# A change to a kernel

A Trainium2 kernel in raw Bass. Each change is traced through the code before it is run; then its result is given, and at the end why.

## The inputs

From the reference program:

~~~python
D_MODEL = 1024
BATCH = 1
SEQ = 256
DEPTH = 1
N_BRANCH = 4
BRANCH_WIDTH = 512
RWKV_HEADS = 8
RWKV_HEAD_DIM = BRANCH_WIDTH // RWKV_HEADS
RWKV_DECAY_RANK = 64
RWKV_ICL_RANK = 64
RWKV_VALUE_RANK = 32
RWKV_GATE_RANK = 128
RWKV_LNX_EPS = 64e-5
HGRN_HEADS = 4
HGRN_HEAD_DIM = BRANCH_WIDTH // HGRN_HEADS
MLSTM_HEADS = 4
MLSTM_HEAD_DIM = BRANCH_WIDTH // MLSTM_HEADS
CHUNK = 64
LRU_BLOCKS = 8
LRU_BLOCK_DIM = BRANCH_WIDTH // LRU_BLOCKS
LRU_C = 8.0
CONV_WIDTH = 4
N_EXPERTS = 32
TOP_K = 4
D_EXPERT = 1024
SWIGLU_LIMIT = 7.0
SWIGLU_ALPHA = 1.702
EXPERT_BLOCK = 128
D_PLE = 256
LN_EPS = 1e-5
NORM_EPS = 1e-6
DEEPNORM_ALPHA = (2 * DEPTH) ** 0.25
DEEPNORM_BETA = (8 * DEPTH) ** -0.25
RWKV_SPLITS = (BRANCH_WIDTH, BRANCH_WIDTH, BRANCH_WIDTH, RWKV_DECAY_RANK, RWKV_ICL_RANK, RWKV_GATE_RANK)
RWKV_COLS = 3 * BRANCH_WIDTH + RWKV_DECAY_RANK + RWKV_ICL_RANK + RWKV_GATE_RANK
HGRN_COLS = 4 * BRANCH_WIDTH
MLSTM_COLS = 4 * BRANCH_WIDTH + 2 * MLSTM_HEADS
def setup_inputs(seed=0):
    out = dict(first_inputs(seed))
    for name, value in second_inputs(seed + 1).items():
        if name != "x":
            out[name + "_2"] = value
    return out
def setup_inputs(seed=0):
    import zlib
    import numpy as np
    out = dict(_drawn_inputs(seed))
    spreads = {}
    factors = {'rwkv_w2': 4.174,
     'rwkv_a0': 3.367,
     'rwkv_k_k': 3.4,
     'rwkv_k_a': 3.491,
     'rwkv_lnx_g': 4.004,
     'rwkv_lnx_b': 6.003,
     'hgrn_norm_w': 3.9,
     'mlstm_conv_b': 5.312,
     'mlstm_i_bias': 200.0,
     'mlstm_norm_w': 3.444,
     'lru_bx': 22.247,
     'lru_ba': 37.956,
     'router_b': 2.779,
     'expert_b_gu': 8.0,
     'expert_b_down': 6.397,
     'ln2_b': 2.947,
     'norm_g_2': 3.534,
     'b_ada_2': 8.0,
     'pool_scale_2': 2.982}
    for name, (base, spread) in spreads.items():
        noise = np.random.default_rng([zlib.crc32(name.encode()), seed]).standard_normal(out[name].shape)
        drawn = base * np.exp(spread * noise) if base else spread * noise
        out[name] = jnp.asarray(drawn.astype(out[name].dtype))
    for name, factor in factors.items():
        out[name] = (out[name] * factor).astype(out[name].dtype)
    return out
~~~

## The kernel

This version passes the check below. Parts that the changes do not touch are left out, as marked.

~~~python
import numpy as np
import concourse.bass as bass
from concourse import mybir
from contextlib import ExitStack
F32 = mybir.dt.float32
I32 = mybir.dt.int32
ALU = mybir.AluOpType
ACT = mybir.ActivationFunctionType
AX = mybir.AxisListType
P = 128
T = 256
TT = T // P
D = 1024
KD = D // P
W = 512
KW = W // P
CH = 64
# ... lines 18 to 22 left out
CAP = 64
GU = 2 * D
HEADS = 8
UNUSED = ("hgrn_lower_bounds",)
GROUPS = 3
CONST = {}
def _place():
    at = 0
    for name, n in (("ident", 128), ("headsum", 128), ("level", 7 * 128), ("strict64", 128), ("upper64", 128),
                    ("upper", 128), ("strict", 128), ("ones", 256), ("flip", 128), ("slot", 64), ("reset64", 256),
# ... lines 33 to 37 left out
BKT = 384
def constants():
# ... lines 40 to 45 left out
    put("headsum", s // CH == t // CH)
    put("level", np.concatenate([(s // (2 * h) == t // (2 * h)) & (s % (2 * h) < h) & (t % (2 * h) >= h)
                                 for h in (1, 2, 4, 8, 16, 32, 64)], 1))
    put("strict64", (s // CH == t // CH) & (s < t))
    put("upper64", (s // CH == t // CH) & (s <= t))
# ... lines 51 to 53 left out
    put("flip", s + t == P - 1)
    put("slot", np.arange(64)[None, :])
    put("reset64", (np.arange(256) % CH != 0)[None, :])
# ... lines 57 to 59 left out
def bias_tables():
    n = 255 - np.arange(BKT)
# ... lines 62 to 66 left out
    mask = np.zeros((24, BKT), np.float32)
# ... lines 68 to 87 left out
QKV = [f"{c}{g}" for g in range(GROUPS) for c in "QKV"]
UNITS2 = QKV + ["Z", "U", "ZP", "g2a 0", "g2a 1", "Wb2a", "g2p 0", "g2p 1", "Wb2p", "out2 0", "out2 1"]
COL2 = {n: i * W for i, n in enumerate(QKV + ["Z", "U", "ZP", "g2a 0", "g2a 1", "g2p 0", "g2p 1"])}
PROJ = (["D xr 0", "D xr 1", "D gate 0", "D gate 1", "C q 0", "C q 1", "C k 0", "C k 1", "C if",
# ... lines 92 to 94 left out
        + [f"{n} {i}" for n in QKV for i in range(2)] + ["L 0 0", "L 0 1", "L 0 2"]
        + [x for h in range(HEADS) for x in
            ([f"L {h + 1} {i}" for i in range(3)] if h < 7 else []) + [f"{('Z', 'U', 'ZP', 'g2a')[h // 2]} {h % 2}"]]
         + ["g2a 2", "g2a 3"] + [f"g2p {i}" for i in range(4)])
SMALL = ([f"x {i}" for i in range(4)] + ["vectors"]
         + ["D gx 0", "D gx 1", "D ga 0", "D ga 1"]
         + ["C row 0", "C row 1", "C col"] + [f"C S {h}" for h in range(4)]
         + ["C num 0", "C num 1", "C den", "C yT 0", "C yT 1"]
# ... lines 103 to 110 left out
         + [f"A {n}{l} {i}" for l in range(1, 6) for n in ("X", "D", "DT") if (n, l) != ("D", 5) for i in range(4)]
# ... lines 112 to 114 left out
         + ["A S 0", "A U 1 0", "A U 1 1", "A S 1", "A U 2 0", "A U 2 1", "A S 2", "A U 3 0", "A U 3 1"]
# ... lines 116 to 118 left out
         + ["bias", "ada rows 4", "ada rows 5", "ada 4", "ada 5", "gate8"] + [f"x1 {i}" for i in range(4)] + ["gateB 0", "gateB 1"]
         + ["logits", "pT", "ple 0", "ple 1", "gateT", "rank", "ple 2", "ple 3"] + [f"pp {i}" for i in range(4)]
         + [f"h {i}" for i in range(4)]
         + [f"{n} {h}" + s_ for h in range(HEADS) for n, s_ in (("T", " 0"), ("T", " 1"), ("T", " 2"), ("O", ""))]
# ... lines 123 to 132 left out
def proj_no(name):
    return PROJ.index(name)
def small_no(name):
    return SMALL.index(name)
def build(nc, ins, consts, outs):
    stack = ExitStack()
    with stack:
# ... lines 140 to 146 stand in the diff
                signals[name] = stack.enter_context(nc.semaphore(name.replace(" ", "_")))
            return signals[name]
        def room(at, *shape):
            n = int(np.prod(shape))
            v = arena[:, at:at + n]
            if len(shape) == 2:
                v = v.rearrange("p (a b) -> p a b", b=shape[1])
            if len(shape) == 3:
                v = v.rearrange("p (a b c) -> p a b c", b=shape[1], c=shape[2])
            return v
        def over(v, n):
            return v.unsqueeze(len(v.shape)).to_broadcast(list(v.shape) + [n])
        def along(v, n):
            return v.unsqueeze(1).to_broadcast([v.shape[0], n, v.shape[1]])
# ... lines 161 to 176 left out
        def c(name, lo=0, hi=None):
            a, n = CONST[name]
            return CO[:, a + lo:a + (n if hi is None else hi)]
        def pv(name, lo=0, hi=None):
            a, n = VEC[name]
            return PV[:, a + lo:a + (n if hi is None else hi)]
# ... lines 183 to 241 left out
        X = room(at, 16, P); WU = room(at, TT, W); Ut = room(at + 1024, TT, W); at += 2048
# ... lines 243 to 245 left out
        Ysum = room(sl[2], TT * 8, CH)
        Ysq = room(sl[3], TT * 8, CH)
# ... lines 248 to 285 left out
        acc_bank = proj_bank
# ... lines 287 to 293 left out
        HOT = room(at, BKT)[0:32]; at += BKT
# ... lines 295 to 297 left out
        BM = room(at, BKT)[0:24]; at += BKT
        TAB = room(at, BKT)[0:24]; at += BKT
# ... lines 300 to 302 left out
        mod_a = room(at + 36, 8); den = room(at + 44, 2, 4); nmax = room(at + 52, 2, 4)
# ... lines 304 to 310 left out
        for g in range(GROUPS):
# ... lines 312 to 316 left out
        HK = room(at, 24, T); at += 24 * T
        PB = [room(at, 1152), room(at + 1152, 1152)]; at += 2304
        PTr = room(at, 1152); at += 1152
        attn = room(at, TT, W); at += 1024
# ... lines 321 to 338 left out
        def unit_source(name):
# ... lines 340 to 342 left out
            for n, b in enumerate("ABCD"):
# ... lines 344 to 373 left out
        def unit2_used(name):
# ... lines 375 to 378 left out
            if name.startswith("g2"):
                return sig("proj_full"), proj_no(f"{name[:-1]}{2 * int(name[-1]) + 1}") + 1
            return sig("proj_full"), proj_no(f"{name} 1") + 1
        def expert_unit(e, u):
            if u < 4:
                src = ins["expert_w_gu"][0, bass.ds(e, 1), u * 2 * P:(u + 1) * 2 * P, :]
                return src.rearrange("e (k p) n -> p (e k) n", p=P), (2, GU)
            src = ins["expert_w_down"][0, bass.ds(e, 1), (u - 4) * 4 * P:(u - 3) * 4 * P, :]
# ... lines 387 to 390 left out
        def unit_used(name):
# ... lines 392 to 401 left out
            if name in ("C if", "A x"):
                return sig("proj_full"), proj_no(name) + 1
            if name.startswith("G"):
                return sig("proj_full"), proj_no(f"{name[:-1]}{2 * int(name[-1]) + 1}") + 1
            return sig("proj_full"), proj_no(f"{name} 1") + 1
        block = stack.enter_context(nc.Block())
        @block.sync
        def _(sp):
            sp.dma_start(XTOK, ins["x"][0].rearrange("(j p) d -> p j d", p=P)).then_inc(sig("x_loaded"), 16)
            for n, name in enumerate(UNITS):
# ... lines 412 to 429 left out
                    else:
                        sp.wait_ge(sig("y_full"), i)
                    sp.dma_start(expert_room(u), expert_unit(i % EXPERTS, u)[0]).then_inc(sig(f"expert_in_{u}"), 16)
            sp.wait_ge(sig("experts_done"), 1)
            for n, name in enumerate(UNITS2):
                if n >= 3:
# ... lines 436 to 442 stand in the diff
                sp.wait_ge(sig("final"), j + 1)
                sp.dma_start(outs[0][0, j * P:(j + 1) * P, :], x3[:, j, :]).then_inc(sig("stored"), 16)
            sp.wait_ge(sig("stored"), 16 * TT)
        @block.gpsimd
        def _(pool):
            pool.dma_start(ifb[0:4, 0:1], ins["mlstm_i_bias"].rearrange("a b -> b a")).then_inc(sig("ifb_loaded"), 16)
# ... lines 449 to 460 left out
            for n, (lo, src) in enumerate(((0, ins["c_2"][0]), (8, ins["norm_g_2"][0]), (16, ins["b_ada_2"][0]))):
                cnt = 24 if n == 2 else 8
                pool.dma_start(PROW2[lo:lo + cnt, :], src.rearrange("(a b) -> a b", b=P)).then_inc(sig("prow2_loaded"), 16)
            for l in range(6):
# ... lines 465 to 468 left out
                else:
                    pool.wait_ge(sig("small_full"), small_no(f"A X{l - 1} 3") + 1)
                pool.tensor_tensor(NTm, NT, along(c("level", l * P, l * P + P), 16), ALU.mult).then_inc(sig("NTm_ready"), 1)
# ... lines 472 to 477 left out
            pool.dma_start(bcb, ins["ln1_b"][0].partition_broadcast(P)).then_inc(sig("ln1_loaded"), 16)
            pool.wait_ge(sig("merged"), 4)
            pool.memset(BGU, 0.0).then_inc(sig("bgu_zero"), 1)
            pool.wait_ge(sig("bgu_zero"), 1)
            for dst, src in ((RW, ins["router_w"][0].rearrange("(k p) e -> p k e", p=P)),
                             (RB, ins["router_b"][0].partition_broadcast(P)),
# ... lines 484 to 491 stand in the diff
            pool.wait_ge(sig("small_full"), small_no("O 7") + 1)
            pool.dma_start(POOLW, ins["pool_w_2"][0].rearrange("g c e -> c g e")).then_inc(sig("poolw_loaded"), 16)
            pool.dma_start(fing, ins["final_g_2"].partition_broadcast(P)).then_inc(sig("fing_loaded"), 16)
        @block.tensor
        def _(pe):
# ... lines 497 to 500 left out
            def proj(name):
                n = proj_no(name)
                if n >= 4:
                    pe.wait_ge(sig("proj_out"), n - 3)
                return proj_bank[n % 4]
# ... lines 506 to 510 left out
            def ones_channels(what, banks=(0, 1)):
                w = unit(what)
                for b in banks:
# ... lines 514 to 521 left out
                    mm.then_inc(sig("proj_full"), 1)
            def ones_tokens(what):
                w = unit(what)
                for j in range(TT):
# ... lines 526 to 528 left out
                    mm.then_inc(sig("proj_full"), 1)
# ... lines 530 to 567 left out
            mm.then_inc(sig("proj_full"), 1)
# ... lines 569 to 579 left out
            for n, r in enumerate((uC, mC)):
# ... lines 581 to 592 left out
            pe.wait_ge(sig("proj_out"), proj_no("C v 1") + 1)
# ... lines 594 to 602 left out
            ps = small("C den")
# ... lines 604 to 643 left out
            pe.wait_ge(sig("proj_out"), proj_no("B i 1") + 1)
# ... lines 645 to 657 left out
            for nm, lo, hi, wt in (("w", 0, 64, WA2), ("a", 64, 128, WA2), ("g", 0, 128, G2)):
                for i in range(2):
                    ps = small(f"A {nm} {i}")
                    for m in range(2):
                        rhs = zmix[lo:hi, 13 if nm == "g" else 12, :]
                        mm = pe.matmul(ps[:, m * T:m * T + T], wt[lo:hi, (2 * i + m) * P:(2 * i + m + 1) * P], rhs, start=True, stop=True)
# ... lines 664 to 732 left out
            for l in range(1, 6):
# ... lines 734 to 738 left out
                pe.wait_ge(sig("small_out"), small_no(f"A X{l} 3") + 1)
# ... lines 740 to 787 left out
            for i in range(4):
                j, odd = divmod(i, 2)
                ps = small(f"A Y {i}")
                for pair in range(4):
                    h = 2 * pair + odd
                    o = ps[:, pair * CH:pair * CH + CH]
                    pe.matmul(o, RbT[:, mat(j, h), :], Ut[:, j, h * CH:h * CH + CH], start=True, stop=False, skip_group_check=True)
                    mm = pe.matmul(o, RkT[:, mat(j, h), :], Vt[:, j, h * CH:h * CH + CH], start=False, stop=True, skip_group_check=True)
                    for cp in range(2):
                        ch = 2 * j + cp
                        if ch > 0:
                            mm = pe.matmul(ps[64 * cp:64 * cp + 64, pair * CH:pair * CH + CH], head(rA, h, ch * CH, ch * CH + CH),
                                           S_all[64 * odd:64 * odd + 64, ch, pair * CH:pair * CH + CH], start=False, stop=True,
# ... lines 801 to 814 left out
            pe.matmul(small("bias")[0:24, 0:BKT], RELB, HOT, start=True, stop=True).then_inc(sig("small_full"), 1)
# ... lines 816 to 874 left out
            pe.wait_ge(sig("proj_out"), proj_no("G A 3") + 1)
# ... lines 876 to 884 left out
            def scatter():
                for j in range(TT):
                    for half in range(2):
                        lo = CAP * half
                        mm = pe.matmul(acc_bank[2 * j + half][:, :], PTW[lo:lo + CAP, j * P:j * P + P], YSB[lo:lo + CAP, :],
# ... lines 890 to 893 left out
            pe.nop().then_inc(sig("ptw_full"), 1)
            pe.wait_ge(sig("total_ready"), 1)
            n_steps = pe.value_load(total[0:1, 0:1], min_val=EXPERTS, max_val=EXPERTS * T // CAP)
            with pe.Fori(0, n_steps) as i:
                pe.wait_ge(sig("xg_ready"), i + 1)
                for k in range(KD):
# ... lines 900 to 902 left out
                    for n, bank in enumerate((gate_bank, up_bank)):
# ... lines 904 to 909 left out
                for n, bank in enumerate((gate_bank, up_bank)):
# ... lines 911 to 945 left out
            def channels2(what, banks=(0, 1)):
                w = unit2(what)
                for b in banks:
                    name = f"{what} {b}" if what[:2] != "g2" else f"{what[:-1]}{int(what[-1]) * 2 + b}"
                    ps = proj(name)
                    for m in range(2):
                        for k in range(KD):
                            mm = pe.matmul(ps[:, m * T:m * T + T], w[:, k, (2 * b + m) * P:(2 * b + m + 1) * P], HT[:, k, :],
                                           start=k == 0, stop=k == KD - 1)
                    mm.then_inc(sig("proj_full"), 1)
            def tokens2(what, tiles_=(0, 1)):
                w = unit2(what)
                for j in tiles_:
                    ps = proj(f"{what} {j}")
                    for k in range(KD):
                        mm = pe.matmul(ps[:, :], HT[:, k, j * P:j * P + P], w[:, k, :], start=k == 0, stop=k == KD - 1)
                    mm.then_inc(sig("proj_full"), 1)
# ... lines 963 to 979 left out
            pe.wait_ge(sig("small_out"), small_no("h 3") + 1)
            for n in QKV:
                (tokens2 if n[0] == "V" else channels2)(n)
            def scores(h):
                ho = 64 * (h % 2)
                for b, parts in enumerate((((0, 1, 0), (1, 1, 256)), ((2, 1, 0),), ((0, 0, 0), (1, 0, 128), (2, 0, 256)))):
# ... lines 986 to 1011 stand in the diff
                    pe.matmul(ps[:, CH:2 * CH], PTr[:, n * P:n * P + P], vK[n // 2][:, n % 2, h * CH:h * CH + CH], start=n == 0, stop=n == 5)
                for n in range(3):
                    mm = pe.matmul(ps[:, 0:CH], PTr[:, (6 + n) * P:(7 + n) * P], vK[n][:, 0, h * CH:h * CH + CH], start=n == 0, stop=n == 2)
                mm.then_inc(sig("small_full"), 1)
            channels2("g2a 1")
            pe.wait_ge(sig("attn_done"), 1)
            for i in range(2):
                ps = small(f"aT {i}")
                for m in range(2):
                    for j in range(TT):
                        mm = pe.transpose(ps[:, m * T + j * P:m * T + j * P + P], attn[:, j, (2 * i + m) * P:(2 * i + m + 1) * P], ident)
# ... lines 1023 to 1032 left out
            channels2("g2p 0")
            channels2("g2p 1")
# ... lines 1035 to 1045 left out
        def _(act):
            count = {}
            def do(ins_, s="act_chain"):
                count[s] = count.get(s, 0) + 1
                ins_.then_inc(sig(s), 1)
                act.wait_ge(sig(s), count[s])
            def out(name, dst, func=ACT.Copy, src=None):
                n = proj_no(name)
                act.wait_ge(sig("proj_full"), n + 1)
                ps = proj_bank[n % 4]
                v = ps[:, :] if src is None else src(ps)
                if len(dst.shape) == 3 and src is None:
                    v = ps[:, :].rearrange("p (a b) -> p a b", b=dst.shape[2])
                act.activation(dst, v, func).then_inc(sig("proj_out"), 1)
# ... lines 1060 to 1071 left out
            do(act.activation(lam[:, 1], lam[:, 0], ACT.Exp), "lam_exp")
# ... lines 1073 to 1081 left out
            do(act.activation(lt1, lt1, ACT.Sigmoid, scale=2.0 * float(np.sqrt(2.0 / np.pi))), "D_gelu_sig")
            act.wait_ge(sig("D_loga"), 1)
            do(act.activation(lt2, ga, ACT.Tanh, scale=-1.0), "D_tanh")
            do(act.activation(ga, ga, ACT.Exp), "D_a")
# ... lines 1086 to 1092 left out
            do(act.activation(e1C, e1C, ACT.Exp, scale=-1.0), "C_exp")
# ... lines 1094 to 1101 left out
            do(act.activation(wC, wC, ACT.Exp, scale=-1.0), "C_w")
            do(act.activation(emC, colC[:, 1, :], ACT.Exp, scale=-1.0), "C_em")
            def rsqrt(v, wait, s, n=1):
                act.wait_ge(sig(wait), n)
                do(act.activation(v, v, ACT.Ln))
                do(act.activation(v, v, ACT.Exp, scale=-0.5), s)
# ... lines 1108 to 1111 left out
            act.wait_ge(sig("proj_out"), proj_no("B g 1") + 1)
            do(act.activation(tB, qB, ACT.Sigmoid))
            do(act.activation(kB, fB, ACT.Sigmoid, scale=-1.0))
# ... lines 1115 to 1117 left out
            do(act.activation(cB, cB, ACT.Exp, scale=-1.0))
            do(act.activation(cB, cB, ACT.Ln, bias=1.0), "B_ln")
            gates("D", 0)
            PROJ_FILL = [f"A {x} {b}" for x in "rkv" for b in range(2)]
            fill = dict(enumerate(PROJ_FILL + ["A x"]))
            for l in range(9):
                if l < 8:
                    act.wait_ge(sig("B_diff"), l + 1)
                    act.activation(eBs[l % 2], eBs[l % 2], ACT.Exp).then_inc(sig("B_exp"), 1)
# ... lines 1127 to 1146 left out
            do(act.activation(e1A, cumA, ACT.Exp, scale=-E_HALF))
            do(act.activation(e3A, e2A, ACT.Exp, scale=-E_HALF))
            do(act.activation(e2A, cumA, ACT.Exp, scale=E_HALF), "A_exps")
            gates("C", 1, (2, 3))
            gates("B", 2)
            gates("A", 3, (0, 1))
            rsqrt(stA[:, 1, :], "A_var", "A_rstd")
# ... lines 1154 to 1159 stand in the diff
            do(act.activation(PG, PG, ACT.Sigmoid), "ple_sig")
            act.wait_ge(sig("gathered"), 1)
            act.activation(XG, x_bank[:, :].rearrange("p (a b) -> p a b", b=CAP), ACT.Copy).then_inc(sig("xg_ready"), 1)
            act.wait_ge(sig("total_ready"), 1)
            n_steps = act.value_load(total[0:1, 0:1], min_val=EXPERTS, max_val=EXPERTS * T // CAP)
            with act.Fori(0, n_steps) as i:
                act.wait_ge(sig("g_ready"), i + 1)
                act.activation(SGH, GH, ACT.Sigmoid, scale=1.702).then_inc(sig("sig_ready"), 1)
# ... lines 1168 to 1174 left out
            act.nop().then_inc(sig("last_y_ready"), 1)
            for j in range(TT):
                rsqrt(rs2[:, j:j + 1], "ln2_var", "ln2_rstd", j + 1)
            for j in range(TT):
                act.wait_ge(sig("x2_done"), j + 1)
                do(act.activation(base[:, j, :], x2[:, j, :], ACT.Square, accum_out=ss2[:, j:j + 1]), "squares2")
            for j in range(TT):
                rsqrt(ss2[:, j:j + 1], "rms2_var", "rms2_rstd", j + 1)
            for g in range(GROUPS):
                for b in range(2):
                    out(f"Q{g} {b}", qT[g][:, 2 * b:2 * b + 2, :])
                for b in range(2):
                    out(f"K{g} {b}", kT[g][:, 2 * b:2 * b + 2, :])
                for j in range(TT):
# ... lines 1189 to 1198 stand in the diff
                    if h >= 1:
                        act.wait_ge(sig("small_full"), small_no(f"T {h - 1} 2") + 1)
                        act.wait_ge(sig("small_out"), small_no(f"O {h - 1}") + 1)
                    exponentials(h + 1)
                b = h % 2
                if h < 2:
                    out(f"Z {b}", zat[:, b, :])
                elif h < 4:
                    out(f"U {b}", u0[:, 2 * b:2 * b + 2, 16:])
                elif h < 6:
                    out(f"ZP {b}", zp[:, 2 * b:2 * b + 2, :])
                else:
                    out(f"g2a {b}", SG[:, 2 * b:2 * b + 2, :], ACT.Sigmoid)
            act.wait_ge(sig("small_full"), small_no("T 7 2") + 1)
            act.wait_ge(sig("proj_out"), proj_no("ZP 1") + 1)
            do(act.activation(zsig, zat, ACT.Sigmoid), "zsig")
            do(act.activation(zpsig, zp, ACT.Sigmoid), "zpsig")
            for n, before in (("g2a", 0), ("g2p", 1)):
                if before:
                    act.wait_ge(sig("merged2"), before)
                for i in range(2 if n == "g2a" else 0, 4):
                    out(f"{n} {i}", SG[:, 2 * i:2 * i + 2, :], ACT.Sigmoid)
            for j in range(TT):
                act.wait_ge(sig("x3_ready"), j + 1)
                do(act.activation(squares[:, j, :], x3[:, j, :], ACT.Square, accum_out=ss3[:, j:j + 1]), "squares3")
# ... lines 1224 to 1226 left out
        def _(dve):
            count = {}
            def do(ins_, s="dve_chain"):
                count[s] = count.get(s, 0) + 1
                ins_.then_inc(sig(s), 1)
                dve.wait_ge(sig(s), count[s])
# ... lines 1233 to 1239 left out
            TTn, TS, STT = dve.tensor_tensor, dve.tensor_scalar, dve.scalar_tensor_tensor
            def merge(b, first):
                for i in range(4):
                    ps = full(f"Wb {b} {i}")
                    g, m = SG[:, 2 * i:2 * i + 2, :], MERGED[:, 2 * i:2 * i + 2, :]
                    dve.wait_ge(sig("proj_out"), proj_no(f"G {b} {i}") + 1)
                    if first:
                        do(TTn(m, tiles(ps), g, ALU.mult), "small_out")
                    else:
                        do(TTn(g, tiles(ps), g, ALU.mult), "small_out")
                        do(TTn(m, m, g, ALU.add))
                dve.nop().then_inc(sig("merged"), 1)
            for g in range(4):
                do(dve.tensor_copy(XT[:, 2 * g:2 * g + 2, :], tiles(full(f"x {g}"))), "small_out")
# ... lines 1254 to 1259 left out
            do(TS(lam[:, 2], lam[:, 1], 1.0, None, ALU.add), "lam_u")
            do(STT(lam[:, 4], lam[:, 2], -1.0, lam[:, 1], ALU.add, ALU.subtract))
            do(dve.reciprocal(lam[:, 0], lam[:, 2]))
# ... lines 1263 to 1266 left out
            do(TS(lam[:, 4], lam[:, 4], 8.0, None, ALU.mult))
            dve.wait_ge(sig("proj_out"), proj_no("D xr 1") + 1)
            def conv(dst, src, w, b, tiles_):
                for m in range(tiles_):
                    do(TS(dst[:, m, :], src[:, m, 0:T], w(0, m), b(m), ALU.mult, ALU.add))
# ... lines 1272 to 1274 left out
            dve.nop().then_inc(sig("D_conv"), 1)
            dve.wait_ge(sig("proj_out"), proj_no("D gate 1") + 1)
            do(TTn(lt1, lgate, lgate, ALU.mult))
            do(TS(lt1, lt1, 0.044715, 1.0, ALU.mult, ALU.add))
            do(TTn(lt1, lt1, lgate, ALU.mult), "D_gelu")
            for nm, dst in (("gx", gx), ("ga", ga)):
                bias = "lru_bx" if nm == "gx" else "lru_ba"
                for i in range(2):
                    do(TTn(dst[:, 2 * i:2 * i + 2, :], tiles(full(f"D {nm} {i}")), over(pv(bias, 2 * i, 2 * i + 2), T), ALU.add), "small_out")
            dve.nop().then_inc(sig("D_gates"), 1)
# ... lines 1285 to 1298 left out
            def log_sigmoid(dst, f, e1, e2, absf, u1, ln, exp, tmp, tmp2, meanwhile):
# ... lines 1300 to 1302 left out
                do(TS(e2, e1, 1.0, None, ALU.add), u1)
                do(TS(tmp, e1, 1.0, None, ALU.add))
                do(STT(tmp2, tmp, -1.0, e1, ALU.add, ALU.subtract))
                do(dve.reciprocal(tmp, tmp))
# ... lines 1307 to 1310 left out
            dve.wait_ge(sig("proj_out"), proj_no("C if") + 1)
            dve.wait_ge(sig("ifb_loaded"), 32)
            do(TS(iC, iC, ifb[0:4, 0:1], None, ALU.add))
            do(TS(fC, fC, ifb[0:4, 1:2], None, ALU.add))
            def conv_qk():
                conv(qk, cz, lambda tap, m: pv("mlstm_conv_w", 8 * tap + m, 8 * tap + m + 1), lambda m: pv("mlstm_conv_b", m, m + 1), 8)
                dve.nop().then_inc(sig("C_conv"), 1)
# ... lines 1318 to 1333 left out
            for i in range(2):
                ps = full(f"C row {i}")
                for m in range(2):
                    h = 2 * i + m
                    do(TS(wC[:, h, 0:T], ps[:, m * T:m * T + T], colC[:, 0, h:h + 1], 0.0, ALU.subtract, ALU.max))
                    do(TS(wC[:, h, T:T + P], ps[:, m * T + P:m * T + T], colC[:, 0, 4 + h:5 + h], 0.0, ALU.subtract, ALU.max),
                       "small_out" if m == 1 else "dve_chain")
            full("C col")
            do(TS(emC, colC[:, 1, :], 0.0, None, ALU.add), "small_out")
            dve.nop().then_inc(sig("C_dist"), 1)
            dve.wait_ge(sig("C_w"), 1)
            do(TTn(wC[:, :, 0:P], wC[:, :, 0:P], along(c("upper"), 4), ALU.mult))
            do(TTn(wC[:, :, T:T + P], wC[:, :, T:T + P], along(c("upper"), 4), ALU.mult))
            for h in range(4):
                do(TTn(sC[:, h, :], full(f"C S {h}")[:, 0:384], wC[:, h, :], ALU.mult), "small_out")
            dve.nop().then_inc(sig("C_weights"), 1)
            for j in range(TT):
                do(dve.tensor_copy(hC[:, 4 * j:4 * j + 4, :], tiles(full(f"C num {j}"), P)), "small_out")
            do(dve.tensor_copy(denC, full("C den")[:, 0:8]), "small_out")
# ... lines 1353 to 1355 left out
            do(dve.reciprocal(stC[:, 0, :], stC[:, 0, :]))
            do(TTn(hC, hC, over(stC[:, 0, :], P), ALU.mult))
            def centre(v, sq, mean, var, n, eps):
                do(dve.tensor_reduce(mean, v, AX.X, ALU.add))
                do(TS(mean, mean, 1.0 / n, None, ALU.mult))
                do(TTn(v, v, over(mean, n), ALU.subtract))
                do(TTn(sq, v, v, ALU.mult))
                do(dve.tensor_reduce(var, sq, AX.X, ALU.add))
            centre(hC, hC2, stC[:, 1, :], stC[:, 2, :], P, 1e-6)
            do(TS(stC[:, 2, :], stC[:, 2, :], 1.0 / P, 1e-6, ALU.mult, ALU.add), "C_var")
            dve.wait_ge(sig("C_rstd"), 1)
            do(TTn(hC, hC, over(stC[:, 2, :], P), ALU.mult), "C_normed")
            dve.wait_ge(sig("proj_out"), proj_no("B g 1") + 1)
# ... lines 1369 to 1378 left out
            dve.nop().then_inc(sig("C_done"), 1)
# ... lines 1380 to 1397 left out
            def shifted(n):
                dve.wait_ge(sig("proj_out"), proj_no("A r 0") + n + 1)
# ... lines 1400 to 1404 left out
                do(TTn(aB[:, 4 * j:4 * j + 4, :], tiles(full(f"B diag {j}"), P), along(ident, 4), ALU.mult), "small_out")
# ... lines 1406 to 1410 left out
            for l in range(8):
# ... lines 1412 to 1416 left out
                dve.nop().then_inc(sig("B_level"), 1)
# ... lines 1418 to 1421 left out
            do(dve.tensor_copy(aX, tiles(full("B cross"), P)), "small_out")
            shifted(6)
            dve.nop().then_inc(sig("A_mixed"), 1)
# ... lines 1425 to 1427 left out
                do(dve.tensor_copy(o2[:, 4 * j:4 * j + 4, :], tiles(full(f"B o {j}"), P)), "small_out")
# ... lines 1429 to 1432 left out
                do(dve.tensor_copy(ADAROW[i][:, i % 2, :], full(f"ada rows {i}")[:, :]), "small_out")
# ... lines 1434 to 1438 left out
            for nm, dst in (("w", e2A), ("a", aA), ("g", gA)):
# ... lines 1440 to 1443 left out
                        do(dve.tensor_copy(d, ps), "small_out")
                    else:
                        do(TTn(d, ps, over(pv("rwkv_w0" if nm == "w" else "rwkv_a0", 2 * i, 2 * i + 2), T), ALU.add), "small_out")
                if nm == "a":
                    dve.nop().then_inc(sig("A_lowrank"), 1)
# ... lines 1449 to 1453 left out
                do(dve.tensor_copy(e1A[:, 2 * i:2 * i + 2, :], tiles(full(f"A kk {i}"))), "small_out")
            dve.nop().then_inc(sig("A_kksum"), 1)
# ... lines 1456 to 1466 left out
            dve.nop().then_inc(sig("B_done"), 1)
            for i in range(2):
                do(dve.tensor_copy(Vt[:, i, :], full(f"A V {i}")[:, :]), "small_out")
# ... lines 1470 to 1479 left out
                do(TTn(bonusA[:, 2 * i:2 * i + 2, :], tiles(full(f"A bonus {i}")), vA[:, 2 * i:2 * i + 2, :], ALU.mult), "small_out")
# ... lines 1481 to 1489 left out
                    do(dve.tensor_copy(dst[:, i, :], full(f"A {nm} {i}")[:, :]), "small_out")
            ada(1)
            ada_rows(2)
            def masked(name, dst, mask):
                for i in range(4):
                    do(TTn(dst[:, 4 * i:4 * i + 4, :], tiles(full(f"A {name} {i}"), P), along(c(mask), 4), ALU.mult), "small_out")
# ... lines 1496 to 1499 left out
            do(TTn(DTa, NTm, along(ident, 16), ALU.add))
            for i in range(4):
                do(TTn(Da[:, 4 * i:4 * i + 4, :], tiles(full(f"A X0 {i}"), P), along(ident, 4), ALU.add), "small_out")
            ada(3)
            merge("C", False)
            for l in range(1, 6):
                for i in range(4):
                    do(dve.tensor_copy(X[:, 4 * i:4 * i + 4, :], tiles(full(f"A X{l} {i}"), P)), "small_out")
# ... lines 1508 to 1511 left out
                        do(TTn(m[:, 4 * i:4 * i + 4, :], tiles(full(f"A {nm}{l} {i}"), P), m[:, 4 * i:4 * i + 4, :], ALU.add), "small_out")
# ... lines 1513 to 1515 left out
                do(dve.tensor_copy(GT[:, :, j * P:j * P + P], tiles(full(f"A GT {j}"), P)), "small_out")
            for j in range(TT):
                do(dve.tensor_copy(WU[:, j, :], full(f"A W {j}")[:, :]), "small_out")
            for j in range(TT):
                do(dve.tensor_copy(Ut[:, j, :], full(f"A U0 {j}")[:, :]), "small_out")
            dve.nop().then_inc(sig("A_u"), 1)
            for ch in range(4):
                j, po = ch // 2, 64 * (ch % 2)
                if ch > 0:
                    for odd in range(2):
                        u = Ut[po:po + 64, j, :].rearrange("p (a r v) -> p a r v", r=2, v=CH)[:, :, odd, :]
                        ps = full(f"A U {ch} {odd}")[po:po + 64, 0:256].rearrange("p (a v) -> p a v", v=CH)
                        do(TTn(u, ps, u, ALU.add), "small_out")
                    dve.nop().then_inc(sig("A_u"), 1)
                if ch < 3:
                    s = S_all[:, ch + 1, :].rearrange("p (a b) -> p a b", b=CH)
                    decay = over(e1A[:, :, ch * CH + CH - 1], CH)
                    ps = full(f"A S {ch}")[:, 0:256].rearrange("p (a b) -> p a b", b=CH)
                    if ch == 0:
                        do(TTn(s, ps, decay, ALU.mult), "small_out")
                    else:
                        do(TTn(s, ps, S_all[:, ch, :].rearrange("p (a b) -> p a b", b=CH), ALU.add), "small_out")
                        do(TTn(s, s, decay, ALU.mult))
                    dve.nop().then_inc(sig("A_state"), 1)
            dve.nop().then_inc(sig("A_states_done"), 1)
            masked("RbT", RbT, "upper64")
            masked("RkT", RkT, "upper64")
            for i in range(4):
                j, odd = divmod(i, 2)
                ps = full(f"A Y {i}")[:, 0:256].rearrange("p (a v) -> p a v", v=CH)
                do(dve.tensor_copy(Ysum[:, 8 * j + odd:8 * j + 8:2, :], ps), "small_out")
            centre(Ysum, Ysq, stA[:, 0, :], stA[:, 1, :], CH, 64e-5)
            do(TS(stA[:, 1, :], stA[:, 1, :], 1.0 / CH, 64e-5, ALU.mult, ALU.add), "A_var")
            dve.wait_ge(sig("A_rstd"), 1)
            do(TTn(Ysum, Ysum, over(stA[:, 1, :], CH), ALU.mult), "A_normed")
            for i in range(2):
                ps = full(f"A yT {i}")
                for m in range(2):
                    ct = 2 * i + m
                    do(TS(YT["A"][:, ct, :], ps[:, m * T:m * T + T], pv("rwkv_lnx_g", ct, ct + 1), pv("rwkv_lnx_b", ct, ct + 1), ALU.mult, ALU.add),
# ... lines 1556 to 1561 left out
            def centred(v, st, mv, rs, g, j, var):
                do(dve.bn_aggr(mv[:, j, :], st[:, j, :]))
                do(TS(rs[:, j:j + 1], mv[:, j, 1:2], 1e-5, None, ALU.add), var)
# ... lines 1565 to 1569 left out
            for half_ in range(2):
                for j in range(TT):
                    cols = slice(half_ * W, half_ * W + W)
# ... lines 1573 to 1578 left out
            do(TTn(TAB, full("bias")[0:24, 0:BKT], BM, ALU.add), "small_out")
            dve.nop().then_inc(sig("table_done"), 1)
# ... lines 1581 to 1586 left out
                do(dve.tensor_copy(XT[:, 2 * g:2 * g + 2, :], tiles(full(f"x1 {g}"))), "small_out")
            for i in range(2):
                do(dve.tensor_copy(gateB[:, i * W:i * W + W], full(f"gateB {i}")[:, :]), "small_out")
            do(STT(mod_a, MODT[:, 8:16], 1.0, PV2[:, 8:16], ALU.add, ALU.mult))
            dve.wait_ge(sig("router_loaded"), 80)
            do(TTn(lg, full("logits")[:, 0:64].rearrange("p (a b) -> p a b", b=EXPERTS), along(RB, TT), ALU.add), "small_out")
            for j in range(TT):
                do(dve.max(mx8[:, j, :], lg[:, j, :]))
                do(TS(ex[:, j, :], lg[:, j, :], mx8[:, j, 0:1], None, ALU.subtract), "logits_ready" if j == 1 else "dve_chain")
                do(TS(above[:, j, :], lg[:, j, :], mx8[:, j, 3:4], None, ALU.is_gt))
                do(TS(tie[:, j, :], lg[:, j, :], mx8[:, j, 3:4], None, ALU.is_equal))
                do(dve.tensor_tensor_scan(cum[:, j, :], c("ones", 0, EXPERTS), tie[:, j, :], 0.0, ALU.mult, ALU.add))
            do(dve.tensor_reduce(few[:, 0, :], above, AX.X, ALU.add))
            do(TS(few[:, 1, :], few[:, 0, :], -1.0, 4.0, ALU.mult, ALU.add))
# ... lines 1601 to 1605 left out
            do(dve.tensor_reduce(few[:, 2, :], gates_, AX.X, ALU.add))
            do(dve.reciprocal(few[:, 3, :], few[:, 2, :]))
# ... lines 1608 to 1611 left out
                    do(dve.tensor_copy(PG[:, j, half_ * W:half_ * W + W], full(f"ple {2 * half_ + j}")[:, :]), "small_out")
# ... lines 1613 to 1615 left out
            do(dve.tensor_reduce(top[:, 0:1], ps[:, 64:96], AX.X, ALU.max))
            do(STT(rank, ps[:, 0:64].rearrange("p (a b) -> p a b", b=EXPERTS), 4096.0, sel, ALU.add, ALU.mult), "small_out")
            do(TS(rank, rank, -4096.0, None, ALU.add))
            do(TS(top[:, 1:2], top[:, 0:1], float(CAP), 1.0, ALU.is_gt, ALU.add))
            for n in (2, 3):
                do(STT(top[:, 1:2], top[:, 0:1], float(n * CAP), top[:, 1:2], ALU.is_gt, ALU.add))
            do(TS(total, top[:, 1:2], float(EXPERTS), None, ALU.mult), "total_ready")
            embed(1)
            dve.nop().then_inc(sig("ple_ready"), 1)
# ... lines 1625 to 1629 left out
            def pick(dst, e, ready, weight):
                for j in range(TT):
                    if weight:
                        op = TS(dst[:, j, :].rearrange("p (s c) -> p s c", s=2), along(c("slot"), 2), rank[:, j, bass.ds(e, 1)], gates_[:, j, bass.ds(e, 1)], ALU.is_equal, ALU.mult)
                    else:
                        op = TS(dst[:, j, :], c("slot"), rank[:, j, bass.ds(e, 1)], None, ALU.is_equal)
# ... lines 1636 to 1642 left out
            with dve.Fori(0, n_steps) as i:
# ... lines 1644 to 1652 left out
                then(TS(rank[:, :, bass.ds(e, 1)], rank[:, :, bass.ds(e, 1)], -float(CAP), None, ALU.add))
# ... lines 1654 to 1656 left out
                TS(GH, gate_bank[:, :], 7.0, None, ALU.min).then_inc(sig("g_ready"), 1)
                then(TS(UH, up_bank[:, :], 7.0, -7.0, ALU.min, ALU.max))
                dve.tensor_copy(ESEL, c("ident", 0, EXPERTS)[:, bass.ds(nxt, 1)].to_broadcast([P, CAP])).then_inc(sig("esel_ready"), 1)
# ... lines 1660 to 1667 left out
            for j in range(TT):
# ... lines 1669 to 1672 left out
                if j == 1:
                    dve.nop().then_inc(sig("acc_read"), 1)
# ... lines 1675 to 1677 left out
            for j in range(TT):
                dve.wait_ge(sig("squares2"), j + 1)
                do(TS(ss2[:, j:j + 1], ss2[:, j:j + 1], 1.0 / D, 1e-6, ALU.mult, ALU.add), "rms2_var")
            for j in range(TT):
                dve.wait_ge(sig("rms2_rstd"), j + 1)
                do(TS(base[:, j, :], x2[:, j, :], ss2[:, j:j + 1], None, ALU.mult), "x2n_done")
            for g in range(4):
                ps, j = full(f"h {g}"), g // 2
                for m in range(4):
                    k = 4 * (g % 2) + m
                    do(TS(HT[:, k, j * P:j * P + P], ps[:, m * P:m * P + P], mod_a[:, k:k + 1], MODT[:, k:k + 1], ALU.mult, ALU.add),
# ... lines 1689 to 1701 stand in the diff
                    maxima(h + 1)
                for b in range(3):
# ... lines 1704 to 1714 stand in the diff
            src = u0
            for n in range(4):
                w_, dst = 1 << n, (uA, uB)[n % 2]
                do(TTn(dst[:, n:, w_:], src[:, n:, w_:], src[:, n:, 0:T + 16 - w_], ALU.add))
                if n < 3:
                    do(dve.tensor_copy(dst[:, n:, 0:w_], src[:, n:, 0:w_]))
# ... lines 1721 to 1723 left out
            dve.nop().then_inc(sig("pooled"), 1)
            for i in range(2):
                do(dve.tensor_copy(attnT[:, 2 * i:2 * i + 2, :], tiles(full(f"aT {i}"))), "small_out")
# ... lines 1727 to 1734 left out
            dve.nop().then_inc(sig("pool_done"), 1)
            for n, name in enumerate(("a", "p")):
                for i in range(4):
                    ps = full(f"Wb2{name} {i}")
                    g, m = SG[:, 2 * i:2 * i + 2, :], MERGED2[:, 2 * i:2 * i + 2, :]
                    dve.wait_ge(sig("proj_out"), proj_no(f"g2{name} {i}") + 1)
                    do(TTn(g if n else m, tiles(ps), g, ALU.mult), "small_out")
                    if n:
                        do(TTn(m, m, g, ALU.add))
                dve.nop().then_inc(sig("merged2"), 1)
            for i in range(4):
                half_, j = divmod(i, 2)
                cols = slice(half_ * W, half_ * W + W)
                do(TTn(x3[:, j, cols], full(f"mix2 {i}")[:, :], gateB[:, cols], ALU.mult), "small_out")
                do(TTn(x3[:, j, cols], x3[:, j, cols], x2[:, j, cols], ALU.add), "x3_ready" if half_ else "dve_chain")
            for j in range(TT):
                dve.wait_ge(sig("squares3"), j + 1)
                do(TS(ss3[:, j:j + 1], ss3[:, j:j + 1], 1.0 / D, 1e-6, ALU.mult, ALU.add), "rms3_var")
# ... lines 1753 to 1756 left out
def kernel(**inputs):
# ... lines 1758 to 1763 left out
    for name, a in inputs.items():
# ... lines 1765 to 1768 left out
        ins[name] = nc.dram_tensor(f"in_{name}", a.shape, _mybir.dt.from_np(a.dtype), kind="ExternalInput").ap()
    hot, mask = bias_tables()
    for name, a in (("consts", constants()), ("hot", hot), ("mask", mask)):
        arrays[f"shape_{name}"] = a
        consts[name] = nc.dram_tensor(f"shape_{name}", a.shape, F32, kind="ExternalInput").ap()
    out = nc.dram_tensor("out", (1, T, D), F32, kind="ExternalOutput").ap()
# ... lines 1775 to 1777 left out
~~~

## The check

Each version is built for the chip and then run in the instruction-level simulator with its race detector on. The run must end, and the outputs must be finite and agree with the reference within bounds. A version can fail by a data race, a semaphore race, a deadlock, NaN or inf, wrong values, a read of memory that it has not written, or a refusal by the build. The simulator fills memory that was never written with NaN and refuses most reads of bytes that still belong to an earlier tile. The race detector takes semaphore waits and drains, with what follows from them, as order. Queue order serves between TensorE's matmuls and transposes, except in the row-tile case below; on another engine it does not order a compute instruction's write after an earlier compute instruction's read, whatever the distance. It also counts as data races, when nothing orders them, two engines on one PSUM bank and 32-partition quadrant, reads included; two matmuls from different row tiles of one tiling mode into one bank and quadrant; and two Pool instructions in which different Q7 cores both read or both write the same 16 partitions, the cores being counted from each operand's start partition. A wait on an engine's compute instruction covers its earlier compute instructions. Most reads of SBUF or PSUM bytes last written under another tensor's name are refused, padding included.

## Change 1, to the kernel above

~~~diff
--- before.py
+++ after.py
@@ -140,7 +140,7 @@
         arena = stack.enter_context(nc.sbuf_tensor("arena", [P, ARENA], F32))
         proj_bank = [stack.enter_context(nc.psum_tensor(f"proj{i}", [P, 512], F32)) for i in range(4)]
         small_bank = [stack.enter_context(nc.psum_tensor(f"small{i}", [P, 512], F32)) for i in range(4)]
-        scratch = nc.dram_tensor("bias_rows", (24, BKT), F32).ap()
+        scratch = nc.dram_tensor("bias_rows", (P, 24, BKT), F32).ap()
         signals = {}
         def sig(name):
             if name not in signals:
@@ -436,7 +436,7 @@
                     sp.wait_ge(*unit2_used(UNITS2[n - 3]))
                 if n == 3:
                     sp.wait_ge(sig("table_stored"), 16)
-                    tab = bass.AP(tensor=scratch.tensor, offset=0, ap=[[1, P], [BKT, 24], [1, T]])
+                    tab = bass.AP(tensor=scratch.tensor, offset=P - 1, ap=[[24 * BKT - 1, P], [BKT, 24], [1, T]])
                     sp.dma_start(HK, tab).then_inc(sig("hankel_loaded"), 16)
                 sp.dma_start(weights2(name), unit2_source(name)[0]).then_inc(sig(f"unit2_in_{n % 3}"), 16)
             for j in range(TT):
@@ -484,8 +484,6 @@
                              (BD, ins["expert_b_down"][0]), (BGU[0:EXPERTS], ins["expert_b_gu"][0]),
                              (PTOK, ins["p"][0, 0].rearrange("(j p) d -> p j d", p=P))):
                 pool.dma_start(dst, src).then_inc(sig("router_loaded"), 16)
-            pool.wait_ge(sig("table_done"), 1)
-            pool.dma_start(scratch, TAB).then_inc(sig("table_stored"), 16)
             pool.wait_ge(sig("base_done"), 1)
             pool.dma_start(ln2g, ins["ln2_g"][0].partition_broadcast(P)).then_inc(sig("ln2_loaded"), 16)
             pool.dma_start(ln2b, ins["ln2_b"][0].partition_broadcast(P)).then_inc(sig("ln2_loaded"), 16)
@@ -986,26 +984,24 @@
                     ps = proj(f"L {h} {b}")
                     for g, j, at_ in parts:
                         n = T if j else P
-                        pe.matmul(ps[:, at_:at_ + n], c("flip"), HK[:, g * HEADS + h, T - n:T], start=True, stop=False)
                         mm = pe.matmul(ps[:, at_:at_ + n], qT[g][ho:ho + 64, h // 2, j * P:j * P + P], kT[g][ho:ho + 64, h // 2, 0:n],
-                                       start=False, stop=True)
+                                       start=True, stop=True)
                     mm.then_inc(sig("proj_full"), 1)
-            pe.wait_ge(sig("hankel_loaded"), 16)
             pe.wait_ge(sig("proj_out"), proj_no("V2 1") + 1)
             scores(0)
             for h in range(HEADS):
                 if h < HEADS - 1:
                     scores(h + 1)
-                if h < 2:
-                    tokens2("Z", (h,))
-                else:
-                    channels2(("U", "ZP", "g2a 0")[h // 2 - 1], (h % 2,))
-                pe.wait_ge(sig("proj_out"), proj_no(f"L {h} 2") + 1)
+                pe.wait_ge(sig("exp_done"), 2 * (h + 1))
                 for b in range(3):
                     ps = small(f"T {h} {b}")
                     for m in range(4 if b < 2 else 1):
                         mm = pe.transpose(ps[:, m * P:m * P + P], PB[h % 2][:, (4 * b + m) * P:(4 * b + m + 1) * P], ident)
                     mm.then_inc(sig("small_full"), 1)
+                if h < 2:
+                    tokens2("Z", (h,))
+                else:
+                    channels2(("U", "ZP", "g2a 0")[h // 2 - 1], (h % 2,))
                 ps = small(f"O {h}")
                 pe.wait_ge(sig("small_out"), small_no(f"T {h} 2") + 1)
                 for n in range(6):
@@ -1154,6 +1150,8 @@
             gates("A", 3, (2, 3))
             for j in range(TT):
                 rsqrt(rs1[:, j:j + 1], "ln1_var", "ln1_rstd", j + 1)
+            act.wait_ge(sig("table_done"), 1)
+            act.dma_start(scratch.rearrange("p h c -> h p c"), along(TAB, P)).then_inc(sig("table_stored"), 16)
             act.wait_ge(sig("logits_ready"), 1)
             do(act.activation(ex, ex, ACT.Exp), "router_exp")
             act.wait_ge(sig("ple_ready"), 1)
@@ -1189,10 +1187,12 @@
                     out(f"V{g} {j}", vK[g][:, j, :])
             def exponentials(h):
                 act.wait_ge(sig("max_ready"), h + 1)
-                for b, (lo, n) in enumerate(((0, 512), (512, 256), (768, 384))):
-                    j = 1 if b < 2 else 0
-                    act.activation(PB[h % 2][:, lo:lo + n], proj_bank[proj_no(f"L {h} {b}") % 4][:, 0:n], ACT.Exp, scale=0.125,
-                                   bias=nmax[:, h % 2, j:j + 1], accum_out=den[:, h % 2, b:b + 1]).then_inc(sig("proj_out"), 1)
+                for b in range(3):
+                    act.nop().then_inc(sig("proj_out"), 1)
+                for j, (lo, n) in enumerate(((0, 768), (768, 384))):
+                    v = PB[h % 2][:, lo:lo + n]
+                    act.activation(v, v, ACT.Exp, scale=0.125, bias=nmax[:, h % 2, j:j + 1],
+                                   accum_out=den[:, h % 2, j:j + 1]).then_inc(sig("exp_done"), 1)
             exponentials(0)
             for h in range(HEADS):
                 if h < HEADS - 1:
@@ -1689,13 +1689,17 @@
                        "small_out" if m == 3 else "dve_chain")
             do(dve.memset(u0[:, :, 0:16], 0.0))
             def maxima(h):
-                for b in range(3):
-                    n = proj_no(f"L {h} {b}")
-                    dve.wait_ge(sig("proj_full"), n + 1)
-                    do(dve.tensor_reduce(nmax[:, h % 2, 1 + b:2 + b] if b < 2 else nmax[:, h % 2, 0:1],
-                                         proj_bank[n % 4][:, 0:(512, 256, 384)[b]], AX.X, ALU.max))
-                do(TTn(nmax[:, h % 2, 1:2], nmax[:, h % 2, 1:2], nmax[:, h % 2, 2:3], ALU.max))
+                for b, (gs, lo, n) in enumerate(((slice(0, 2), 0, T), (slice(2, 3), 2 * T, T), (slice(0, 3), 3 * T, P))):
+                    k = proj_no(f"L {h} {b}")
+                    dve.wait_ge(sig("proj_full"), k + 1)
+                    bias = HK.rearrange("p (g h) c -> p g h c", g=GROUPS)[:, gs, h, T - n:T]
+                    w_ = bias.shape[1] * n
+                    do(TTn(PB[h % 2][:, lo:lo + w_].rearrange("p (g c) -> p g c", c=n),
+                           proj_bank[k % 4][:, 0:w_].rearrange("p (g c) -> p g c", c=n), bias, ALU.add))
+                for j, (lo, n) in enumerate(((0, 768), (768, 384))):
+                    do(dve.tensor_reduce(nmax[:, h % 2, j:j + 1], PB[h % 2][:, lo:lo + n], AX.X, ALU.max))
                 do(TS(nmax[:, h % 2, 0:2], nmax[:, h % 2, 0:2], -0.125, None, ALU.mult), "max_ready")
+            dve.wait_ge(sig("hankel_loaded"), 16)
             maxima(0)
             for h in range(HEADS):
                 if h < HEADS - 1:
@@ -1704,11 +1708,10 @@
                     n = 512 if b < 2 else P
                     do(dve.tensor_copy(PTr[:, 512 * b:512 * b + n], full(f"T {h} {b}")[:, 0:n]), "small_out")
                 d = den[:, h % 2, :]
-                do(TTn(d[:, 1:2], d[:, 0:1], d[:, 1:2], ALU.add))
-                do(dve.reciprocal(d[:, 1:3], d[:, 1:3]))
+                do(dve.reciprocal(d[:, 0:2], d[:, 0:2]))
                 ps = full(f"O {h}")
-                do(TS(attn[:, 1, h * CH:h * CH + CH], ps[:, CH:2 * CH], d[:, 1:2], None, ALU.mult))
-                do(TS(attn[:, 0, h * CH:h * CH + CH], ps[:, 0:CH], d[:, 2:3], None, ALU.mult), "small_out")
+                do(TS(attn[:, 1, h * CH:h * CH + CH], ps[:, CH:2 * CH], d[:, 0:1], None, ALU.mult))
+                do(TS(attn[:, 0, h * CH:h * CH + CH], ps[:, 0:CH], d[:, 1:2], None, ALU.mult), "small_out")
             dve.wait_ge(sig("zsig"), 1)
             do(TTn(attn, attn, zat, ALU.mult))
             do(TTn(attn, attn, zsig, ALU.mult), "attn_done")
~~~

### Trace

1. Hunks, in order.
 - `scratch` grows from (24, 384) to (128, 24, 384) fp32 in DRAM.
 - SP's hand-built read becomes offset 127, ap `[[9215,128],[384,24],[1,256]]`, into `HK`.
 - Pool loses its `table_done` wait and its TAB store.
 - PE drops the `flip` matmul and the `hankel_loaded` wait, waits on `exp_done` instead of `proj_out` of `L h 2`, and places the T transposes before Z/U/ZP/g2a.
 - ACT gains the TAB store on `table_stored`. `exponentials` becomes three nops on `proj_out` and two in-place activations on PB with `exp_done`.
 - DVE waits on the hankel before `maxima(0)`; `maxima` adds the bias in HK to the scores from PSUM into PB, and reduces twice.
 - The `den` indices are renumbered.

2. Does the replicated table give the same bias? The store writes `scratch[p,h,c] = TAB[h,c]`, with destination `h p c` and source `along(TAB, P)`, both [24,128,384]. The load address for (p,h,c) is 127 + 9215p + 384h + c = 9216p + 384h + (127-p+c), which is `TAB[h,127-p+c]`. The old HK held `TAB[h,p+c]` and flip selected row 127-m, giving `TAB[h,127-m+c]`. These are equal. The last column index is 127+255 = 382 < 384. The last address is 127+1170305+8832+255 = 1179519, below 1179648. Every byte read was stored.

3. Is the new DMA legal and ordered? It is issued from ACT, does not cast, and repeats only its source. The destination names each element once. The Trainium skill's DMA page limits HWDGE to 65,535 descriptors per engine. With slowest dim 24, k is 12, so 2 × 128 = 256 rows per engine. ACT waits `table_done`, whose nop follows `do(TTn(TAB, ...), "small_out")`, which waits for itself. SP waits `table_stored` at 16, one DMA. The order closes.

4. Can ACT stall at `table_done`? DVE's work before that nop follows `ln1_var`/`ln1_rstd`, which ACT has already served in the loop just above. The `bias` matmul comes earlier in SMALL than the logits work. ACT's next product, `router_exp`, is consumed after `logits_ready`, later on DVE. Some lines between are left out; the printed ones show no cycle. Pool's later DMAs keep `base_done`, and the old Pool never waited for its TAB store either.

5. PE scores. Bank parts for `L h 0` are columns 0 and 256, for `L h 1` column 0, for `L h 2` columns 0, 128 and 256. Each is one matmul with start and stop set, on disjoint columns, so a later start clearing bits harms nothing. All parts in one bank use the same `ho`, so no two row tiles meet in a bank there. The next user of the bank waits on `proj_out`.

6. `maxima` operands. b=0: HK slice [P,2,256], PSUM 512 as [2,256], PB 0:512. b=1: [P,1,256], PB 512:768. b=2: [P,3,128] from columns 128:256 of HK, PB 768:1152. The old bias slice was `T - n:T` too, and row `g*HEADS+h` matches the `(g h)` split. One PSUM input and one SBUF input, fp32 output in SBUF: legal on VectorE. `hankel_loaded` is waited before the first read. Each `do` waits for its own completion, so the reductions see finished bytes.

7. PB reuse. `maxima(h+1)` writes PB[(h+1)%2], last read by transposes `T h-1`. DVE evacuated those in its iteration h-1 through `full(...)`; ACT's exponentials(h-1) precede the transposes by `exp_done`. For h=0 and 1 the first writes come after `L 0 2`, which PE issued after `proj_out` of V2 1, so all older ACT work is complete. PB has no race. `nmax[(h+1)%2]` is covered by the same chain.

8. `exp_done`: two per head; PE waits 2, 4, ..., 16. Head h ends at 2(h+1), so both activations are done before T h. Only ACT increments it.

9. Numbering. nmax and den column 0 now belong to j=1 (768 columns) and column 1 to j=0 (384). `attn[:, 1]` uses `ps[:, CH:2*CH]` and `d[:, 0:1]`; `attn[:, 0]` uses `d[:, 1:2]`. This agrees with PE's O, six j=1 blocks into CH:2CH. Scale 0.125 and bias -0.125·max are as before. ACT rewrites den[(h+1)%2] only after `small_out` of `O h-1`, so DVE's reads of it are done.

10. Deadlock? Let b be the index of L00. L10–12 are b+3..b+5, Z0 is b+6, L20–22 are b+7..b+9, Z1 is b+10.
 - h=0: L12 waits `proj_out` b+2, met by nops after maxima(0), which needs only L00–02. L10 waits b and L11 waits b+1. T 0 waits exp_done 2. Z0 waits b+3, met by the nops.
 - Middle h=3: L4 2 = b+17 waits b+14, covering L3 2 at b+13. Its nop is in ACT's iteration 2, which waits O 1 and max_ready 4, both earlier on PE and DVE. Then T 3, Z-type, O 3.
 - h=7: no scores; exponentials(7) ran in iteration 6, which waited O 5.
 DVE issues maxima(h+1) before evacuating T h, and PE issued scores(h+1) before T h. No cycle appears. T and O keep their order in SMALL, and L and Z theirs in PROJ.

11. The nops on `proj_out`. Could a nop's increment pass a pending `out`? The PSUM page of the Trainium skill warns that a nop can fire while earlier engine work is in flight. For L reads the reader is DVE; each nop follows `max_ready`, which DVE signals after completing its reads, so bank release is sound. Exponentials(0) follows completed V2 1.
 For h ≥ 1 the prior ACT engine instruction that raises `proj_out` is out of item h-1, index b+2+4h. L(h+1) 2 waits only b+2+4h, covering index b+1+4h, so `max_ready` h+2 does not imply that activation is complete. If three nops overtook it, Z h's wait at b+3+4h could be met while ACT still reads that bank.

12. Does the check see that? The check states that a wait on an engine's compute instruction covers its earlier compute instructions, so a wait met by a nop covers the earlier `out`, and by ACT's order the (b+3+4h)th increment is that activation itself. In time the nops also come after O h-1, scores(h+1) and several DVE passes, long after one 512-column activation. Step 11's suspicion closes under the stated rule, though it is the weakest place.

13. Late reuse: `POOLW` and `fing` wait for `O 7`, which waits `small_out` of T 7 2, after maxima(7) on DVE. The last HK read is therefore ordered before them.

14. Weighing: addresses, columns, counts and lifetimes agree. The riskiest new access is the reuse of L banks released by `act.nop().then_inc(sig("proj_out"), 1)`; `act.wait_ge(sig("max_ready"), h + 1)` closes it for DVE's reads. The residual doubt is mixing nop and activation increments on `proj_out`. A pass is forecast.

Verdict before the run: it passes the check (chance of passing: 77 in 100).

### Result

The version failed with a semaphore race.

~~~text
SemaphoreRace: Activation (I-3777) increments semaphore 145:proj_out from 69 to 70 and is not ordered after PE (I-2875)'s wait for it >= 69, which can be met by Activation (I-3773) (incremented it to 69) and also by this update: on hardware the wait may pass after either.
~~~

## Trying a fix

Step 11 found this. Likely I-3773 is `out("Z 0", ...)` raising `proj_out` to 69, I-3777 the first nop of `exponentials(2)` raising it to 70, and I-2875 PE's wait for `Z 1`. `exponentials` must first wait for every earlier `proj_out` increment, at every head.

~~~diff
--- before.py
+++ after.py
@@ -1188,4 +1188,5 @@
             def exponentials(h):
                 act.wait_ge(sig("max_ready"), h + 1)
+                act.wait_ge(sig("proj_out"), proj_no(f"L {h} 0"))
                 for b in range(3):
                     act.nop().then_inc(sig("proj_out"), 1)
~~~

Before `exponentials(h)` ACT has issued exactly `proj_no(f"L {h} 0")` increments of `proj_out`, so the new wait holds only once the last `out` has completed, and the nops then follow the increments PE counted. It cannot deadlock, since all of those increments stand earlier in ACT's own queue. A wrong count is unlikely; the remaining risk is a second fault in the later heads or the tail, which the stop at 70 hid. Chance of passing: 85 in 100.

The patched version passed the check.

The run confirms that the check passes with the wait; it was not run on a chip. The patch cures the fault and gives up the overlap of the nops with the preceding `out`. "at every head" is too broad: heads 2 to 7 need the wait; before heads 0 and 1 the last `out` is V2 1, already complete through `max_ready`. The naming of I-3773, I-3777 and I-2875 rests partly on the left-out PROJ lines.

## Why change 1 failed

A wait for at least a count must not be satisfiable by an increment that is ordered neither after the wait nor after the increments it counted. `exponentials` raises `proj_out` by nops, while `out` raises it on an activation, and a nop does not wait for an activation in flight. `max_ready` and `small_out` of O 0 do not depend on the completion of Z 0's activation.

The earlier kernel attached these increments to the exponential activations themselves, which follow `out` in the engine's own order.

The Trainium skill's PSUM page says a nop's increment can fire while engine work is in flight. A chip may therefore let PE overwrite Z 0's bank during ACT's read; this was not run.

The trace in hindsight. Step 12 went wrong. Step 11 had found the place: "`max_ready` h+2 does not imply that activation is complete". Step 12 closed it with "by ACT's order the (b+3+4h)th increment is that activation itself", which assumes that increments arrive in issue order, the point in question. It stretched "a wait on an engine's compute instruction covers its earlier compute instructions" to a nop, though the PSUM page cited in step 11 warns against that. "Long after one 512-column activation" is timing, not order.

One overtaking nop is already enough: with `out("Z 0", ...)` pending the count is b+6, and one nop gives b+7, which meets the wait for `Z 1`. Step 7 misnamed a wait without harm: the first PB write in `maxima(0)` waits only for `L 0 0`, not `L 0 2`, but PE issued `L 0 0` after the same `proj_out` wait. Comparing `n - 3` for Z 1 with the increments around b+7 would have shown this before the run.

To carry over. When an increment moves from an engine instruction to a nop on a semaphore that instructions of that engine also raise, check every wait that does not count the nop's increment but that the nop could meet: its increment must be ordered after the wait, or after the increments that the wait counts. A wait by the engine for its own pending increments before the nop supplies the second order; issue order and elapsed time do not.
